# Transformer layer: gated recurrence, differential attention, mixing, seven-product feed-forward

A Trainium2 kernel in Tile, and a series of changes to it. Each change is traced through the code, then its result is given.

The kernel runs one layer over 1,088 tokens: a gated recurrence, differential attention, a mixing projection with layer norm, and a convolutional feed-forward. Operands are split into a rounded part and a remainder, and three matmuls per block on TensorE add up their products in PSUM. The up-projection forms each two-by-two block product from seven products, whose weights come from the generator `seven_weights` and whose token operands come from `split_tokens` and `seven_tokens`. Tiles rotate through tagged slots: `wraw`, `wsum`, `whi` and `wlo` for weights, `mc` and `mz` for tokens, `u` for results and `mm` for PSUM banks. Tile derives waits from reads, writes and slot releases, so a slot is rewritten only after the last reader of its earlier tile.

## The inputs

The reference program's inputs, by name, type and shape:

~~~text
x_prompt: float32 [1, 1024, 1024]
x_sample: float32 [1, 64, 1024]
cache_k: float32 [1, 1, 1024, 8, 128]
cache_v: float32 [1, 1, 1024, 8, 128]
state_hgrn: float32 [1, 1, 8, 128, 128]
state_ffn_conv: float32 [1, 1, 2, 5632]
w_in: float32 [1, 1024, 9216]
hg_lb_logits: float32 [2, 1024]
hg_norm_g: float32 [1, 128]
da_lambda_q1: float32 [1, 64]
da_lambda_k1: float32 [1, 64]
da_lambda_q2: float32 [1, 64]
da_lambda_k2: float32 [1, 64]
da_subln_g: float32 [1, 128]
w_br_hg: float32 [1, 1024, 1024]
w_br_da: float32 [1, 1024, 1024]
w_out: float32 [1, 1024, 1024]
ln1_g: float32 [1, 1024]
ln1_b: float32 [1, 1024]
w_up: float32 [1, 1024, 5632]
conv_w: float32 [1, 3, 5632]
conv_b: float32 [1, 5632]
w_down: float32 [1, 2816, 1024]
ln2_g: float32 [1, 1024]
ln2_b: float32 [1, 1024]
~~~

## The kernel

This version passes the check below. Parts that the changes do not touch are left out, as marked.

~~~python
from contextlib import ExitStack
import numpy as np
import concourse.bass as bass
import concourse.bacc as bacc
import concourse.tile as tile
from concourse import mybir
from concourse.bass_utils import run_bass_kernel_spmd
F32 = mybir.dt.float32
F32R = mybir.dt.float32r
I32 = mybir.dt.int32
AF = mybir.ActivationFunctionType
ALU = mybir.AluOpType
AX = mybir.AxisListType
PSUM = bass.MemoryType.PSUM
DRAM = bass.MemoryType.DRAM
TCK = {"schedule_with_timeline_sim": True}
P = 128
D = 1024
KT = D // P
TP = 1024
TS = 64
T = TP + TS
H = 8
DFF = 2816
NF = DFF // P
EPS = 1e-5
ALPHA = 2.0 ** 0.25
LAM_INIT = 0.2
SUBG = 1.0 - LAM_INIT
NEG = -1e30
SC = 2.0 ** -32
CHUNKS = ((0, 364), (364, 362), (726, 362))
QW = T // 4
QUARTERS = tuple((i * QW, QW) for i in range(4))
PRODUCTS = {"1": "b11", "2": "b21", "3": "b22", "4": "t4", "5": "t1", "6": "t2", "7": "t3"}
LEVELS = (64, 32, 16)
BASE = 8
GATES = (3, 1, 1, 2, 2, 2, 2, 2)
def ceil_even(n):
    return n + (n & 1)
class K:
    def __init__(self, tc, a, o, dbg=None):
        self.tc, self.nc, self.a, self.o = tc, tc.nc, a, o
        self.dbg = dbg or {}
        self.uid = 0
    def nm(self, s):
        self.uid += 1
        return f"{s}_{self.uid}"
    def load_w(self, src, kt=KT):
        nc = self.nc
        out = []
        for k0 in range(0, kt, 4):
            kn = min(4, kt - k0)
            raw = self.wtile("wraw", F32)
            nc.sync.dma_start(raw[:, :kn, :], src[:, k0:k0 + kn, :])
            out += self.split_w(raw, kn)
        return out
    def wtile(self, tag, dt):
        pools = self.wps[tag]
        i = self.wi[tag] = self.wi.get(tag, -1) + 1
        wp, wb = pools[i % len(pools)]
        return wp.tile([P, 4, P], dt, tag=tag, name=self.nm(tag), bufs=wb)
    def split_w(self, raw, kn=4):
        nc = self.nc
        hi, lo = self.wtile("whi", F32R), self.wtile("wlo", F32R)
        nc.scalar.copy(hi[:, :kn, :], raw[:, :kn, :])
        nc.vector.tensor_tensor(lo[:, :kn, :], raw[:, :kn, :], hi[:, :kn, :].bitcast(F32), ALU.subtract)
        return [(hi[:, k, :], lo[:, k, :]) for k in range(kn)]
    def seven_weights(self, w, c1, c2, early=False):
        nc = self.nc
        G = nc.gpsimd
        def load(k0, c):
            t = self.wtile("wraw", F32)
            nc.sync.dma_start(t, w[k0 * P:(k0 + 4) * P, c:c + P].rearrange("(k p) c -> p k c", p=P))
            return t
        def comb(x, y, op):
            t = self.wtile("wsum", F32)
            G.tensor_tensor(t, x, y, op)
            return t
        a11 = load(0, c1)
        yield self.split_w(a11)
        if early:
            yield self.split_w(load(4, c1))
        a21 = load(0, c2)
        s1 = comb(a21, load(4, c2), ALU.add)
        yield self.split_w(s1)
        if early:
            a11 = load(0, c1)
        s2 = comb(s1, a11, ALU.subtract)
        yield self.split_w(s2)
        a12 = load(4, c1)
        if not early:
            yield self.split_w(a12)
        yield self.split_w(comb(a11, a21, ALU.subtract))
        yield self.split_w(comb(a12, s2, ALU.subtract))
        yield self.split_w(load(4, c2))
    def split_tokens(self, out, n, z, tile):
        hi, lo = tile(n + "h"), tile(n + "l")
        self.nc.scalar.copy(hi, z)
        self.nc.vector.tensor_tensor(lo, z, hi.bitcast(F32), ALU.subtract)
        out[n] = [(hi[:, k, :], lo[:, k, :]) for k in range(4)]
    def seven_tokens(self, out, za, zb, tile, eng):
        G = self.nc.gpsimd
        (b11, b21), (b12, b22) = za, zb
        t1 = b11
        eng.tensor_tensor(t1, b12, b11, ALU.subtract)
        self.split_tokens(out, "t1", t1, tile)
        t3 = b12
        G.tensor_tensor(t3, b22, b12, ALU.subtract)
        self.split_tokens(out, "b22", b22, tile)
        t2 = b22
        eng.tensor_tensor(t2, b22, t1, ALU.subtract)
        self.split_tokens(out, "t2", t2, tile)
        self.split_tokens(out, "t3", t3, tile)
        t4 = b21
        G.tensor_tensor(t4, b21, t2, ALU.subtract)
        self.split_tokens(out, "t4", t4, tile)
        return out
    def seven_products(self, lanes, tmp, order="1562734"):
        nc = self.nc
        V, S = nc.vector, nc.scalar
        st = [{} for _ in lanes]
        for n in order:
            xn = PRODUCTS[n]
            ws = {}
            for (gen, x, put), d in zip(lanes, st):
                w = ws[gen] = ws[gen] if gen in ws else next(gen)
                bank = {"1": "A", "2": "A", "5": "C", "3": "C"}.get(n, "B")
                first = bank not in d
                if first:
                    d[bank] = self.mm.tile([P, 512], F32, tag="mm", name=self.nm("mm"))
                ps = d[bank][:, :QW]
                for k in range(4):
                    (hi, lo), (xh, xl) = w[k], x[xn][k]
                    for i, (l, r) in enumerate(((hi, xh), (hi, xl), (lo, xh))):
                        nc.tensor.matmul(ps, l, r, start=(first and k == 0 and i == 0), stop=(k == 3 and i == 2),
                                         skip_group_check=not first)
                if n in "156":
                    t = d[n] = tmp.tile([P, QW], F32, tag=f"p{n}", name=self.nm("p" + n), bufs=2)
                    if n == "1":
                        S.copy(t, ps)
                    else:
                        V.tensor_tensor(t, ps, d["1"], ALU.add)
                    continue
                row, half, other = {"2": (0, 0, None), "7": (1, 1, "5"), "3": (0, 1, "6"), "4": (1, 0, "1")}[n]
                for sl, dst in put(row, half):
                    if other is None:
                        S.copy(dst, ps[:, sl])
                    else:
                        V.tensor_tensor(dst, ps[:, sl], d[other][:, sl], ALU.add)
    def wcols(self, w, c0):
        return w[:, c0:c0 + P].rearrange("(k p) c -> p k c", p=P)
    def proj_chunk(self, pool, w, xh, xl, cw):
        nc = self.nc
        ps = pool.tile([P, 512], F32, tag="mm", name=self.nm("mm"))
        n = len(xh)
        for k in range(n):
            hi, lo = w[k]
            ops = ((hi, xh[k]), (hi, xl[k]), (lo, xh[k]))
            for i, (l, r) in enumerate(ops):
                nc.tensor.matmul(ps[:, :cw], l, r[:, :cw], start=(k == 0 and i == 0), stop=(k == n - 1 and i == 2))
        return ps[:, :cw]
    def proj(self, pool, wsrc, x, evac, w=None, chunks=CHUNKS):
        w = w or self.load_w(wsrc)
        for (c0, cw), (xh, xl) in zip(chunks, x):
            evac(c0, cw, self.proj_chunk(pool, w, xh, xl, cw))
    def setup(self, cp):
        nc, a = self.nc, self.a
        self.ident = cp.tile([P, P], F32, name="ident")
        nc.sync.dma_start(self.ident, a["c_ident"])
    def setup_params(self, cp, pp):
        nc, a = self.nc, self.a
        self.eps = cp.tile([P, 1], F32, name="eps")
        nc.gpsimd.memset(self.eps, EPS)
        self.scc = cp.tile([P, 1], F32, name="scc")
        nc.gpsimd.memset(self.scc, SC)
        self.mhalf = cp.tile([P, 1], F32, name="mhalf")
        nc.gpsimd.memset(self.mhalf, -0.5)
        self.ones_v = cp.tile([P, P], F32R, name="ones_v")
        self.ones_d = cp.tile([P, P], F32, name="ones_d")
        self.ones_1 = tmp = cp.tile([P, P], F32, name="ones_1")
# ... lines 182 to 184 left out
        self.par = cp.tile([P, 320], F32, name="par")
        with ExitStack() as es:
            sp = es.enter_context(self.tc.tile_pool(name="setup", bufs=1))
# ... lines 188 to 208 left out
            for gi, g in enumerate(groups):
                n = g[-1][2] + g[-1][1]
                t = sp.tile([P, P], F32, tag="rows", name=f"rows{gi}", bufs=4)
                for s, m, r in g:
                    nc.gpsimd.dma_start(t[r:r + m, :], s)
                ps = pp.tile([P, 512], F32, tag="x", name=f"rps{gi}")
# ... lines 215 to 221 left out
            m = sp.tile([P, 8], F32, name="lbm")
            nc.vector.tensor_tensor(m, l0, l1, ALU.max)
            e0 = sp.tile([P, 8], F32, name="lbe0")
            e1 = sp.tile([P, 8], F32, name="lbe1")
# ... lines 226 to 231 left out
            self.lb = cp.tile([P, 8], F32, name="lb")
            self.oml = cp.tile([P, 8], F32, name="oml")
# ... lines 234 to 236 left out
            self.sg8 = cp.tile([P, 1], F32, name="sg8")
            nc.vector.tensor_scalar(self.sg8, par[:, o_sg:o_sg + 1], SUBG, None, ALU.mult)
            es_ = []
            for i in (1, 2):
                q = sp.tile([P, 64], F32, name=f"lq{i}")
                k = sp.tile([P, 64], F32, name=f"lk{i}")
                nc.gpsimd.dma_start(q, a[f"da_lambda_q{i}"].partition_broadcast(P))
                nc.gpsimd.dma_start(k, a[f"da_lambda_k{i}"].partition_broadcast(P))
                pr = sp.tile([P, 64], F32, name=f"lp{i}")
                nc.vector.tensor_tensor(pr, q, k, ALU.mult)
                s = sp.tile([P, 1], F32, name=f"ls{i}")
# ... lines 248 to 250 left out
            d = sp.tile([P, 1], F32, name="lamd")
            nc.vector.tensor_tensor(d, es_[0], es_[1], ALU.subtract)
            self.nlam = cp.tile([P, 1], F32, name="nlam")
            nc.vector.tensor_scalar(self.nlam, d, LAM_INIT, -1.0, ALU.add, ALU.mult)
            nc.vector.tensor_scalar(self.nlam, self.nlam, 2.0 ** 100, -2.0 ** 100, ALU.min, ALU.max)
            self.dcf = cp.tile([P, 1], F32, name="dcf")
            nc.gpsimd.memset(self.dcf, 1.0)
            nc.vector.tensor_copy(self.dcf[64:128, :], self.nlam[64:128, :])
    def load_x(self, xps, hp, sc):
        nc, a = self.nc, self.a
        xs = [[xps[ci].tile([P, KT, cw], F32R, name=f"x{ci}{i}") for i in range(2)]
# ... lines 262 to 264 left out
        for i in range(9):
# ... lines 266 to 268 left out
            xn = hp.tile([P, D], F32, tag=tag, name=f"xn{i}", bufs=nb)
# ... lines 270 to 272 left out
            ps = sc.tile([P, KT, P], F32, tag="sc", name=f"xps{i}")
# ... lines 274 to 282 left out
    def store_x(self, gp):
        nc = self.nc
        for (c0, cw), (xh, xl) in zip(CHUNKS, self.x):
            for k in range(KT):
                t = gp.tile([P, CHUNKS[0][1]], F32, tag="gt", name=self.nm("xf"), bufs=3)
                nc.gpsimd.tensor_tensor(t[:, :cw], xh[k].bitcast(F32), xl[k].bitcast(F32), ALU.add)
                nc.sync.dma_start(self.s_x[k * P:(k + 1) * P, c0:c0 + cw], t[:, :cw])
    def to_natural(self, pp, src, dst, tag="x"):
        nc = self.nc
        for g in range(3):
            n = 4 if g < 2 else 1
            ps = pp.tile([P, 512], F32, tag=tag, name=self.nm("nat"))
            m = P if g < 2 else TS
            for i in range(n):
                c = g * 4 + i
                nc.tensor.transpose(ps[:m, i * P:(i + 1) * P], src[:, c * P:c * P + m], self.ident)
            nc.scalar.copy(dst[:m, g * 4:g * 4 + n, :], ps[:m, :n * P].rearrange("p (n e) -> p n e", e=P))
    def hgrn(self, h, mm, sc, xs, hp, w0=None):
# ... lines 301 to 303 left out
        V, S, G = nc.vector, nc.scalar, nc.gpsimd
        sg = hp.tile([P, 2, T], F32, tag="sg", name=f"sg{h}", bufs=2)
        q = hp.tile([P, T], F32, tag="q", name=f"q{h}", bufs=2)
        vT = hp.tile([P, T], F32, tag="vT", name=f"vT{h}", bufs=1)
        def ev(dst, eng):
            def f(c0, cw, ps):
                (S.copy if eng == 0 else V.tensor_copy)(dst[:, c0:c0 + cw], ps)
            return f
# ... lines 312 to 316 left out
        vn = hp.tile([P, 9, P], F32, tag="vn", name=f"vn{h}", bufs=2)
# ... lines 318 to 321 left out
        k = hp.tile([P, T], F32, tag="k", name=f"k{h}", bufs=1)
# ... lines 323 to 325 left out
        b = hp.tile([P, T], F32, tag="b", name=f"b{h}", bufs=1)
        V.tensor_tensor_scan(b, self.rst, f, 0.0, ALU.mult, ALU.add)
        att = self.att[h % 2]
        def blocks(t, B):
            n = 8 if B == P else T // B
            return t[:, :n * B].rearrange("p (n b) -> p n b", b=B)
        def lvl(B):
            hb = B // 2
            n = 8 if B == P else T // B
            X = hp.tile([P, T], F32, tag="X", name=self.nm("X"), bufs=2)
# ... lines 336 to 340 left out
            Pt = hp.tile([P, T], F32, tag="P", name=self.nm("P"), bufs=2)
# ... lines 342 to 347 left out
            ps = sc.tile([P, 512], F32, tag="sc", name=self.nm("lv"))
# ... lines 349 to 379 left out
        smp = xs.tile([P, 512], F32, tag="x", name=self.nm("smp"))
        for B in (P,) + LEVELS:
            lvl(B)
        X = hp.tile([P, T], F32, tag="X", name=self.nm("X"), bufs=2)
# ... lines 384 to 386 left out
        Qp = hp.tile([P, T], F32, tag="P", name=self.nm("Qp"), bufs=2)
# ... lines 388 to 391 left out
        for g in range(2):
            ps = sc.tile([P, 4, P], F32, tag="sc", name=self.nm("bs"))
# ... lines 394 to 399 left out
        KK = hp.tile([P, T], F32, tag="X", name=self.nm("KK"), bufs=2)
# ... lines 401 to 405 left out
        kn = hp.tile([P, 9, P], F32, tag="kn", name=f"kn{h}", bufs=1)
# ... lines 407 to 409 left out
        Qb = hp.tile([P, T], F32, tag="P", name=self.nm("Qb"), bufs=2)
        V.tensor_tensor(Qb, eb, q, ALU.mult)
        U = []
        for g in range(2):
            u = sc.tile([P, 4, P], F32, tag="sc", name=self.nm("U"))
# ... lines 415 to 417 left out
        U2 = xs.tile([P, 512], F32, tag="x", name=self.nm("U2"))
        nc.tensor.matmul(U2[:, :P], kn[:64, 8, :], vn[:64, 8, :], start=True, stop=True)
        st = hp.tile([P, 10, P], F32, tag="st", name=f"st{h}", bufs=1)
# ... lines 421 to 428 left out
        oT = hp.tile([P, T], F32, tag="oT", name=f"oT{h}", bufs=1)
        last = None
        for g in range(3):
            ops = xs.tile([P, 512], F32, tag="x", name=self.nm("o"))
# ... lines 433 to 446 left out
        sq = hp.tile([P, T], F32, tag="X", name=f"sq{h}", bufs=2)
        S.activation(sq, oT, AF.Square)
        sh = hp.tile([P, T], F32R, tag="sh", name=f"sh{h}", bufs=1)
        sl_ = hp.tile([P, T], F32R, tag="sl", name=f"sl{h}", bufs=1)
        G.tensor_copy(sh, sq)
        G.tensor_tensor(sl_, sq, sh.bitcast(F32), ALU.subtract)
        for c0, cw in CHUNKS:
            ms = xs.tile([P, 512], F32, tag="x", name=self.nm("ms"))
# ... lines 455 to 461 left out
    def gates(self, mm, gp, js):
        nc = self.nc
        for j in js:
            def ev(c0, cw, ps, j=j):
                g = gp.tile([P, CHUNKS[0][1]], F32, tag="gt", name=self.nm("gt"), bufs=3)
                nc.scalar.copy(g[:, :cw], ps)
                nc.sync.dma_start(self.s_g[j * P:(j + 1) * P, c0:c0 + cw], g[:, :cw])
            self.proj(mm, self.wcols(self.a["w_in"][0], 7168 + j * P), self.x, ev)
    def rms_out(self, av, n, m, rsc, yT, c0, dp, xs):
        nc = self.nc
        V, S, G = nc.vector, nc.scalar, nc.gpsimd
        t = dp.tile([P, n, P], F32, tag=f"rt{n}", name=self.nm("rt"), bufs=1)[:m]
        j = dp.tile([P, n, P], F32, tag=f"rj{n}", name=self.nm("rj"), bufs=1)[:m]
        s = dp.tile([P, 4, n], F32, tag=f"rs{n}", name=self.nm("rs"), bufs=2)[:m]
# ... lines 476 to 483 left out
        ps = xs.tile([P, 512], F32, tag="x", name=self.nm("yt"))
# ... lines 485 to 487 left out
    def da_prep(self, h, mm, dp):
# ... lines 489 to 491 left out
        V, S, G = nc.vector, nc.scalar, nc.gpsimd
        def ev(dst, scale=None):
            def f(c0, cw, ps):
                if scale is None:
                    S.copy(dst[:, c0:c0 + cw], ps)
                else:
                    S.mul(dst[:, c0:c0 + cw], ps, scale)
            return f
        def st(name, shape=(P, T)):
            return dp.tile(list(shape), F32, tag="st", name=f"{name}{h}", bufs=3)
        kT = st("kT")
        self.proj(mm, self.wcols(w, 5120 + c), self.x, ev(kT))
        B = []
        for hf in range(2):
            b = dp.tile([P, 2, 512], F32R, tag="B", name=self.nm("B"), bufs=4)
            kl = dp.tile([P, 512], F32R, tag="KL", name=self.nm("KL"), bufs=1)
# ... lines 508 to 515 left out
        kd2 = dp.tile([P, 2, 64], F32R, tag="kd2", name=f"kd2{h}", bufs=2)
# ... lines 517 to 524 left out
        A = [None] * 4
        for hf in (3, 2, 1, 0):
            t = dp.tile([P, 2, 2, 256], F32R, tag="A", name=self.nm("A"), bufs=5)
# ... lines 528 to 542 left out
        vn = dp.tile([P, 9, P], F32, tag="vn", name=f"dvn{h}", bufs=2)
# ... lines 544 to 546 left out
        ck = dp.tile([P, 8, P], F32, tag="ck", name=f"ck{h}", bufs=1)
        nc.sync.dma_start(ck, a["cache_k"][0, 0, :, h, :].rearrange("(c p) e -> p c e", p=P))
        cv = dp.tile([P, 8, P], F32, tag="cv", name=f"cv{h}", bufs=1)
        nc.sync.dma_start(cv, a["cache_v"][0, 0, :, h, :].rearrange("(c p) e -> p c e", p=P))
        kd = []
        for g in range(2):
            ps = mm.tile([P, 512], F32, tag="mm", name=self.nm("ckt"))
            for j in range(4):
                nc.tensor.transpose(ps[:, j * P:(j + 1) * P], ck[:, g * 4 + j, :], self.ident)
            t = dp.tile([P, 2, 512], F32R, tag="kd", name=self.nm("kd"), bufs=2)
# ... lines 557 to 561 left out
    def da_attend(self, h, prep, sc, xs, avp, dp):
        nc, o = self.nc, self.o
        c = h * P
        V, S, G = nc.vector, nc.scalar, nc.gpsimd
        A, B, vn, cv, kd, qb = prep
        yT = self.yTp.tile([P, T], F32, tag="yT", name=f"yT{h}", bufs=1)
# ... lines 568 to 570 left out
        for i in range(7, -1, -1):
            n = (i + 1) * P
            if i % n4 == n4 - 1:
                rsc = dp.tile([P, n4], F32, tag="rsc", name=self.nm("rsc"), bufs=2)
                av = avp.tile([P, n4, P], F32, tag="av", name=self.nm("av"))
            s = dp.tile([P, 6], F32, tag="sm", name=self.nm("sm"), bufs=4)
            qc = slice((i % 2) * P, (i % 2) * P + P)
            def scores(dst, m):
                for kc in range((n + 511) // 512):
                    kw = min(512, n - kc * 512)
                    for p in range(2):
                        nc.tensor.matmul(dst[:, kc * 512:kc * 512 + kw], A[i // 2][:, p, m, qc],
                                         B[kc][:, m, :kw], start=(p == 0), stop=(p == 1))
            if n > 512:
                E = []
                for m in range(2):
                    ps = sc.tile([P, 1024], F32, tag="sc", name=self.nm("s"))
# ... lines 588 to 590 left out
                    e = dp.tile([P, 1024], F32, tag="E", name=self.nm("E"), bufs=4)
                    S.activation(e[:, :n], ps[:, :n], AF.Exp, bias=s[:, m:m + 1], accum_out=s[:, 2 + m:3 + m])
                    E.append(e[:, :n])
            else:
                ps = sc.tile([P, 2, 512], F32, tag="sc", name=self.nm("s"))
# ... lines 596 to 599 left out
                e = dp.tile([P, 2, 512], F32, tag="E", name=self.nm("E"), bufs=4)
# ... lines 601 to 603 left out
                E = [e[:, 0, :n], e[:, 1, :n]]
# ... lines 605 to 608 left out
            wT = dp.tile([P, 8, P], F32, tag="wT", name=self.nm("wT"), bufs=2)
            for g in range((i + 4) // 4):
                nb = min(4, i + 1 - g * 4)
                ps = xs.tile([P, 512], F32, tag="x", name=self.nm("wt"))
# ... lines 613 to 627 left out
    def decode(self, h, prep, sc, xs, avp, dp, yT):
        nc = self.nc
        V, S, G = nc.vector, nc.scalar, nc.gpsimd
        A, B, vn, cv, kd, qb = prep
        pss = [sc.tile([P, 1024], F32, tag="sc", name=self.nm("sd")) for _ in range(2)]
# ... lines 633 to 636 left out
        s = dp.tile([P, 8], F32, tag="smd", name=self.nm("smd"), bufs=2)
# ... lines 638 to 640 left out
        E = dp.tile([P, 1024], F32, tag="E", name=self.nm("E"), bufs=4)
        E2 = dp.tile([P, 64], F32, tag="E2", name=self.nm("E2"), bufs=1)
# ... lines 643 to 647 left out
        E1 = dp.tile([P, 1024], F32, tag="E", name=self.nm("E"), bufs=4)
        E12 = dp.tile([P, 64], F32, tag="E12", name=self.nm("E12"), bufs=1)
# ... lines 650 to 653 left out
        wT = dp.tile([P, 9, 64], F32, tag="wT", name=self.nm("wTd"), bufs=2)
        ps = xs.tile([P, 512], F32, tag="x", name=self.nm("wtd"))
# ... lines 656 to 658 left out
        ps = xs.tile([P, 512], F32, tag="x", name=self.nm("wtd2"))
        nc.tensor.transpose(ps[:64, :64], E2[:64, :], self.ident[:64, :64])
        S.copy(wT[:64, 8, :], ps[:64, :64])
        av = xs.tile([P, 512], F32, tag="x", name=self.nm("avd"))
# ... lines 663 to 666 left out
    def load_parts(self, scr, pool, tag):
        nc = self.nc
        hs, ls = [], []
        for k in range(KT):
            hi = pool.tile([P, T], F32R, name=f"{tag}h{k}")
            lo = pool.tile([P, T], F32R, name=f"{tag}l{k}")
            raw = lo.bitcast(F32)
            nc.sync.dma_start(raw, scr[k * P:(k + 1) * P, :])
            nc.scalar.copy(hi, raw)
            nc.vector.tensor_tensor(lo, raw, hi.bitcast(F32), ALU.subtract)
            hs.append(hi)
            ls.append(lo)
        return [([t[:, c0:c0 + cw] for t in hs], [t[:, c0:c0 + cw] for t in ls]) for c0, cw in QUARTERS]
    def layer_norm(self, z, cw, og, ob, pp, lp, last=False):
        nc = self.nc
        V, S, G = nc.vector, nc.scalar, nc.gpsimd
        def lt(tag, bufs):
            return lp.tile([P, cw], F32, tag=tag, name=self.nm(tag), bufs=bufs)
        mean = pp.tile([P, 512], F32, tag="mm", name=self.nm("mean"))
        if last:
            for j in range(KT):
                nc.tensor.matmul(mean[:, :cw], self.ones_d, z[j], start=(j == 0), stop=(j == KT - 1))
        else:
            acc = lt("acc", 2)
            V.tensor_tensor(acc, z[0], z[1], ALU.add)
            for j in range(2, KT):
                V.tensor_tensor(acc, acc, z[j], ALU.add)
            nc.tensor.matmul(mean[:, :cw], self.ones_d, acc, start=True, stop=True)
        blocks = [(b, min(P, cw - b)) for b in range(0, cw, P)]
        var = pp.tile([P, 512], F32, tag="mm", name=self.nm("var"))
        sums = [None, None]
        for j in range(KT):
            V.tensor_tensor(z[j], z[j], mean[:, :cw], ALU.subtract)
            i = j % 2 if last else 0
            if sums[i] is None:
                sums[i] = lt("acc", 2)
                S.activation(sums[i], z[j], AF.Square)
                continue
            sq = lt("sq", 3)
            S.activation(sq, z[j], AF.Square)
            (V if i else G).tensor_tensor(sums[i], sums[i], sq, ALU.add)
        sums = [x for x in sums if x is not None]
        for i, (b, n) in enumerate(blocks):
            for j, x in enumerate(sums):
                nc.tensor.matmul(var[:n, i:i + 1], x[:, b:b + n], self.ones_d[:, 0:1], start=(j == 0),
                                 stop=(j == len(sums) - 1))
        rs = lp.tile([P, 2, 3], F32, tag="rs", name=self.nm("rs"), bufs=2)
        rb = pp.tile([P, 512], F32, tag="mm", name=self.nm("rb"))
        full = cw // P
        for n, i0, i1 in ((P, 0, full), (cw % P, full, len(blocks))):
            if i0 < i1:
                V.tensor_scalar(rs[:n, 0, i0:i1], var[:n, i0:i1], EPS, None, ALU.add)
                G.tensor_tensor(rs[:n, 1, i0:i1], rs[:n, 0, i0:i1], self.mhalf[:n].to_broadcast([n, i1 - i0]),
                                ALU.pow)
        for i, (b, n) in enumerate(blocks):
            dg = lp.tile([P, P], F32, tag="dg", name=self.nm("dg"), bufs=2)
            V.tensor_scalar(dg[:n, :n], self.ident[:n, :n], rs[:n, 1, i:i + 1], None, ALU.mult)
            nc.tensor.matmul(rb[:, b:b + n], self.ones_1[:n, :], dg[:n, :n], start=True, stop=True)
        for j in range(KT):
            g, b = self.par[:, og + j:og + j + 1], self.par[:, ob + j:ob + j + 1]
            V.scalar_tensor_tensor(z[j], z[j], g, rb[:, :cw], ALU.mult, ALU.mult)
            S.activation(z[j], z[j], AF.Identity, bias=b)
    def run(self, stop=99):
        tc, nc, a, o = self.tc, self.nc, self.a, self.o
        V, S, G = nc.vector, nc.scalar, nc.gpsimd
        top = ExitStack()
        with top:
            dr = top.enter_context(tc.tile_pool(name="scr", bufs=1, space=DRAM))
            def scratch(name, rows):
                if name in self.dbg:
                    return self.dbg[name]
                return dr.tile([rows, T], F32, name=name)
# ... lines 739 to 745 left out
            cp = top.enter_context(tc.tile_pool(name="const", bufs=1))
            self.setup(cp)
            self.wi = {}
            w1 = (top.enter_context(tc.tile_pool(name="w", bufs=1)), 3)
            self.wps = {k: [w1] for k in ("wraw", "whi", "wlo")}
            gx = ExitStack()
            gp = gx.enter_context(tc.tile_pool(name="gp", bufs=2))
            ex = ExitStack()
            xp = [ex.enter_context(tc.tile_pool(name=f"xT{i}", bufs=1)) for i in range(len(CHUNKS))]
            if True:
                with ExitStack() as es:
                    hp = es.enter_context(tc.tile_pool(name="hg", bufs=1, side="right", reuse_waits="tile"))
                    mm = es.enter_context(tc.tile_pool(name="mm_h", bufs=3, space=PSUM))
                    with tc.tile_pool(name="xps", bufs=2, space=PSUM) as xps, \
                            tc.tile_pool(name="rps", bufs=1, space=PSUM) as rps:
                        w0 = self.load_x(xp, hp, xps)
                        self.setup_params(cp, rps)
                    sc = es.enter_context(tc.tile_pool(name="sc_h", bufs=3, space=PSUM, reuse_waits="tile"))
                    xs = es.enter_context(tc.tile_pool(name="x_h", bufs=2, space=PSUM, reuse_waits="tile"))
                    self.rst = hp.tile([P, T], F32, name="rst")
                    G.memset(self.rst, 1.0)
                    G.memset(self.rst.rearrange("p (n b) -> p n b", b=TS)[:, 0::2, 0:1], 0.0)
                    self.lv = hp.tile([P, 128], I32, name="lv")
                    nc.sync.dma_start(self.lv, a["c_lv"])
                    self.bm = hp.tile([P, P], I32, name="bm")
                    nc.sync.dma_start(self.bm, a["c_base"])
                    self.att = []
                    for i in range(2):
                        t = hp.tile([P, 9, P], F32, name=f"att{i}")
# ... lines 775 to 780 left out
            mm = top.enter_context(tc.tile_pool(name="mm_d", bufs=2, space=PSUM, reuse_waits="tile"))
            es, pes = ExitStack(), ExitStack()
            sc = pes.enter_context(tc.tile_pool(name="sc_d", bufs=2, space=PSUM, reuse_waits="tile"))
            xs = pes.enter_context(tc.tile_pool(name="x_d", bufs=1, space=PSUM, reuse_waits="tile"))
            avp = pes.enter_context(tc.tile_pool(name="av_d", bufs=1, space=PSUM, reuse_waits="tile"))
            self.yTp = es.enter_context(tc.tile_pool(name="yT", bufs=1, side="right", reuse_waits="tile"))
            dp = es.enter_context(tc.tile_pool(name="da", bufs=1, side="right", reuse_waits="tile"))
            self.last_av = None
            self.qbd = []
            for i in range(2):
                t = dp.tile([P, 2, P], F32R, name=f"qbd{i}")
# ... lines 792 to 813 left out
            w2 = top.enter_context(tc.tile_pool(name="w2", bufs=1, side="right", reuse_waits="tile"))
# ... lines 815 to 817 left out
            self.mm = top.enter_context(tc.tile_pool(name="mm_m", bufs=6, space=PSUM, reuse_waits="tile"))
# ... lines 819 to 823 left out
    def br_hg(self, mm, gp):
        nc, a = self.nc, self.a
        V, S = nc.vector, nc.scalar
        CW = CHUNKS[0][1]
        with ExitStack() as es:
            ys = [es.enter_context(self.tc.tile_pool(name=f"yh{i}", bufs=1, reuse_waits="tile")) for i in range(2)]
            yp = es.enter_context(self.tc.tile_pool(name="gb", bufs=2, reuse_waits="tile"))
            own, w = self.wps, self.wps["wraw"]
            more = w * 3 + [(es.enter_context(self.tc.tile_pool(name="w1", bufs=1, reuse_waits="tile")), 1)]
            self.wps = {k: more for k in own}
            for ci, (c0, cw) in enumerate(CHUNKS):
                hs, ls = [], []
                for k in range(KT):
                    hi = ys[ci % 2].tile([P, CW], F32R, tag=f"h{k}", name=self.nm("yhh"))
                    lo = ys[ci % 2].tile([P, CW], F32R, tag=f"l{k}", name=self.nm("yhl"))
# ... lines 839 to 844 left out
                for j in range(KT):
                    if j % 4 == 0:
                        g = yp.tile([P, 4, CW], F32, tag="gb", name=self.nm("gb"), bufs=2)
# ... lines 848 to 851 left out
                    t = gp.tile([P, CW], F32, tag="gt", name=self.nm("t"), bufs=3)
# ... lines 853 to 855 left out
    def mix(self):
        tc, nc, a, o = self.tc, self.nc, self.a, self.o
        V, S, G = nc.vector, nc.scalar, nc.gpsimd
# ... lines 859 to 862 left out
        lp = ms.enter_context(tc.tile_pool(name="lp", bufs=2, **right))
        ydp = ydx.enter_context(tc.tile_pool(name="yd", bufs=1, **right))
        def small(tag):
            return lp.tile([P, QW], F32, tag=tag, name=self.nm(tag), bufs=2)
        yd = self.load_parts(self.s_yd, ydp, "yd")
        m1 = self.hx.enter_context(tc.tile_pool(name="m", bufs=1, reuse_waits="tile"))
        def m1t(name, dt=F32R):
            return m1.tile([P, 4, QW], dt, tag="mc", name=self.nm(name), bufs=16)
        mh = [[m1t(f"mh{q}"), m1t(f"mh{q}")] for q in range(4)]
        ml = [[m1t(f"ml{q}"), m1t(f"ml{q}")] for q in range(4)]
        for j in range(KT):
            def ev(c0, cw, ps, j=j):
                q = c0 // QW
                g, b, t = small("g"), small("b"), small("t")
                nc.sync.dma_start(g, self.s_g[(8 + j) * P:(9 + j) * P, c0:c0 + cw])
                S.activation(g, g, AF.Sigmoid)
                nc.sync.dma_start(b, self.s_a[j * P:(j + 1) * P, c0:c0 + cw])
                V.tensor_tensor(t, ps, g, ALU.mult)
                V.tensor_tensor(t, t, b, ALU.add)
                h = mh[q][j // 4][:, j % 4, :]
                S.copy(h, t)
                V.tensor_tensor(ml[q][j // 4][:, j % 4, :], t, h.bitcast(F32), ALU.subtract)
            self.proj(mm, self.wcols(a["w_br_da"][0], j * P), yd, ev, chunks=QUARTERS)
        ydx.close()
        ms.close()
        m2 = self.hx.enter_context(tc.tile_pool(name="m2", bufs=1, reuse_waits="tile"))
        def m2t(name, dt=F32R, tag="mc"):
            return m2.tile([P, 4, QW], dt, tag=tag, name=self.nm(name), bufs=10 if tag == "mc" else 4)
        self.a0p = self.a0x.enter_context(tc.tile_pool(name="act0", bufs=1, **right))
        self.up = self.ux.enter_context(tc.tile_pool(name="up", bufs=1, **right))
        lx = ExitStack()
        lp = lx.enter_context(tc.tile_pool(name="ln", bufs=2, **right))
        self.xop = []
        pairs = ((0, 2), (1, 3))
        zs = [[[m2t(f"z{q}", F32, tag) for _ in range(2)] for q in qs] for qs, tag in zip(pairs, ("mc", "mz"))]
        for pi, (qs, zz) in enumerate(zip(pairs, zs)):
            for j in range(KT):
                w = self.load_w(self.wcols(a["w_out"][0], j * P))
                for q, z in zip(qs, zz):
                    c0 = q * QW
                    ps = self.proj_chunk(mm, w, [mh[q][k // 4][:, k % 4, :] for k in range(KT)],
                                         [ml[q][k // 4][:, k % 4, :] for k in range(KT)], QW)
                    xr = small("g")
                    nc.sync.dma_start(xr, self.s_x[j * P:(j + 1) * P, c0:c0 + QW])
                    V.scalar_tensor_tensor(z[j // 4][:, j % 4, :], xr, ALPHA, ps, ALU.mult, ALU.add)
            n = [0]
            def optile(name):
                n[0] += 1
                if n[0] <= 8:
                    return m1t(name)
                return m2t(name, tag="mz" if pi == 1 and n[0] > 12 else "mc")
            ops = {}
            for q, z in zip(qs, zz):
                c0 = q * QW
                self.layer_norm([z[k // 4][:, k % 4, :] for k in range(KT)], QW, self.o_l1g, self.o_l1b, lnp, lp,
                                pi == 1)
                for i in range(2):
                    S.dma_start(self.s_r.rearrange("(i k p) t -> i p k t", i=2, p=P)[i, :, :, c0:c0 + QW], z[i])
                if q < 2:
                    self.split_tokens(ops, "b11", z[0], optile)
                    self.split_tokens(ops, "b21", z[1], optile)
            self.xop.append(self.seven_tokens(ops, zz[0], zz[1], optile, V if pi else G))
        lx.close()
    def ffn(self):
        tc, nc, a, o = self.tc, self.nc, self.a, self.o
        V, S, G = nc.vector, nc.scalar, nc.gpsimd
        par = self.par
        DCH = ((0, 256), (256, 288), (544, 288), (832, 256))
        C0, DW = 256, 288
        KEEP = NF - 2
        mm, lnp = self.mm, self.lnp
        cst = self.a0p.tile([P, 4, 44], F32, name="cst")
        a0h = {f: self.a0p.tile([P, C0], F32R, name=f"a0h{f}") for f in range(KEEP, NF)}
        a0l = {f: self.a0p.tile([P, C0], F32R, name=f"a0l{f}") for f in range(KEEP, NF)}
        up = self.up
        cp = self.ux.enter_context(tc.tile_pool(name="upc", bufs=1, side="right", reuse_waits="tile"))
        W = T + 4
        def new_u(f):
            u = up.tile([P, 2, W], F32, tag="u", name=self.nm("u"), bufs=2)
            for i in range(2):
                j = f + i * NF
                G.memset(u[:, i, 0:2], 0.0)
                for r in range(2):
                    G.tensor_copy(u[:, i, TP + 2 + r:TP + 3 + r],
                                  par[:, self.o_st + r * 44 + j:self.o_st + r * 44 + j + 1])
            return u
        def put(u, c):
            def f(row, half):
                t0 = (2 * half + c) * QW
                for s0, s1, off in ((0, TP, 2), (TP, T, 4)):
                    b, e = max(s0, t0), min(s1, t0 + QW)
                    if b < e:
                        yield slice(b - t0, e - t0), u[:, row, b + off:e + off]
            return f
        def weights(f, early=False):
            return self.seven_weights(a["w_up"][0], f * P, (f + NF) * P, early)
        def conv(f, u):
            c = []
            for i in range(2):
                j = f + i * NF
                G.tensor_copy(cst[:, 0:2, j], u[:, i, TP:TP + 2])
                G.tensor_copy(cst[:, 2:4, j], u[:, i, W - 2:W])
                t = cp.tile([P, W], F32, tag="c", name=self.nm("c"), bufs=2)
                S.activation(t[:, :W - 2], u[:, i, :W - 2], AF.Identity,
                             bias=par[:, self.o_cb + j:self.o_cb + j + 1],
                             scale=par[:, self.o_w0 + j:self.o_w0 + j + 1])
                V.scalar_tensor_tensor(t[:, :W - 2], u[:, i, 1:W - 1], par[:, self.o_w1 + j:self.o_w1 + j + 1],
                                       t[:, :W - 2], ALU.mult, ALU.add)
                V.scalar_tensor_tensor(t[:, :W - 2], u[:, i, 2:W], par[:, self.o_w2 + j:self.o_w2 + j + 1],
                                       t[:, :W - 2], ALU.mult, ALU.add)
                c.append(t)
            val, gate = c
            S.activation(gate[:, :W - 2], gate[:, :W - 2], AF.Silu)
            V.tensor_tensor(val[:, :W - 2], val[:, :W - 2], gate[:, :W - 2], ALU.mult)
            if f >= KEEP:
                S.copy(a0h[f], val[:, :C0])
                V.tensor_tensor(a0l[f], val[:, :C0], a0h[f].bitcast(F32), ALU.subtract)
            row = slice(f * P, (f + 1) * P)
            nc.sync.dma_start(self.s_act[row, 0:TP], val[:, 0:TP])
            nc.sync.dma_start(self.s_act[row, TP:T], val[:, TP + 2:W - 2])
        us = [new_u(f) for f in range(2)]
        for c in range(2):
            self.seven_products([(weights(f, c == 1), self.xop[c], put(us[f], c)) for f in range(2)], up,
                                "1256734" if c else "1562734")
        for f in range(2):
            conv(f, us[f])
        for f in range(2, NF):
            u, w = new_u(f), weights(f)
            self.seven_products([(w, self.xop[c], put(u, c)) for c in range(2)], up)
            conv(f, u)
        self.ux.close()
        self.hx.close()
        dx = ExitStack()
        ap = dx.enter_context(tc.tile_pool(name="act", bufs=1, reuse_waits="tile"))
        ft = dx.enter_context(tc.tile_pool(name="ft", bufs=1, side="right", reuse_waits="tile"))
        for i, name in ((0, "conv_prompt"), (2, "conv_sample")):
            ps = lnp.tile([P, 512], F32, tag="mm", name=self.nm("cst"))
            nc.tensor.transpose(ps[:88, :P], cst[:, i:i + 2, :].rearrange("p r j -> p (r j)"), self.ident)
            t = ft.tile([P, P], F32, tag="cso", name=self.nm("cso"), bufs=2)
            V.tensor_copy(t[:88], ps[:88, :P])
            nc.sync.dma_start(o[name][0, 0].rearrange("r (j p) -> (r j) p", p=P), t[:88])
        gb = ft.tile([P, 2, D], F32, name="gb2")
        for i, name in enumerate(("ln2_g", "ln2_b")):
            nc.sync.dma_start(gb[:, i], a[name].partition_broadcast(P))
        wd = a["w_down"][0]
        for ci, (c0, cw) in enumerate(DCH):
            ah, al = [], []
            for f in range(NF):
                if ci == 0 and f >= KEEP:
                    hi, lo = a0h[f], a0l[f]
                else:
                    raw = ap.tile([P, DW], F32, tag="araw", name=self.nm("araw"), bufs=8)
                    nc.sync.dma_start(raw[:, :cw], self.s_act[f * P:(f + 1) * P, c0:c0 + cw])
                    hi = ap.tile([P, DW], F32R, tag="ah", name=self.nm("ah"), bufs=NF + 8)
                    lo = ap.tile([P, DW], F32R, tag="al", name=self.nm("al"), bufs=NF + 8)
                    S.copy(hi[:, :cw], raw[:, :cw])
                    V.tensor_tensor(lo[:, :cw], raw[:, :cw], hi[:, :cw].bitcast(F32), ALU.subtract)
                ah.append(hi)
                al.append(lo)
            rows = [(r, min(P, cw - r)) for r in range(0, cw, P)]
            zn = [ft.tile([P, D], F32, tag="zn", name=self.nm("zn"), bufs=4) for _ in rows]
            sm = ft.tile([P, 3, 12], F32, tag="sm", name=self.nm("sm"), bufs=2)
            for j in range(KT):
                ps = mm.tile([P, 512], F32, tag="mm", name=self.nm("mm"))
# ... lines 1027 to 1035 left out
                hr = ft.tile([P, DW], F32, tag="hr", name=self.nm("hr"), bufs=2)
                nc.sync.dma_start(hr[:, :cw], self.s_r[j * P:(j + 1) * P, c0:c0 + cw])
                z = ft.tile([P, DW], F32, tag="z", name=self.nm("z2"), bufs=2)
                V.scalar_tensor_tensor(z[:, :cw], hr[:, :cw], ALPHA, ps[:, :cw], ALU.mult, ALU.add)
                ps = lnp.tile([P, 3, P], F32, tag="mm", name=self.nm("yt"))
# ... lines 1041 to 1044 left out
            for i, (r, n) in enumerate(rows):
# ... lines 1046 to 1048 left out
                sq = ft.tile([P, D], F32, tag="sq", name=self.nm("sq"), bufs=1)
# ... lines 1050 to 1052 left out
                yo = ft.tile([P, D], F32, tag="yo", name=self.nm("yo"), bufs=2)[:n]
# ... lines 1054 to 1062 left out
_INS = ["x_prompt", "x_sample", "cache_k", "cache_v", "state_hgrn", "state_ffn_conv", "w_in", "hg_lb_logits",
        "hg_norm_g", "da_lambda_q1", "da_lambda_k1", "da_lambda_q2", "da_lambda_k2", "da_subln_g", "w_br_hg",
        "w_br_da", "w_out", "ln1_g", "ln1_b", "w_up", "conv_w", "conv_b", "w_down", "ln2_g", "ln2_b"]
_OUTS = [("y_prompt", (1, TP, D)), ("y_sample", (1, TS, D)), ("k_prompt", (1, 1, TP, H, P)),
# ... lines 1067 to 1069 left out
def constants():
    s = np.arange(P)[:, None]
    lv = []
    for B in LEVELS[1:]:
        col = np.arange(64)[None, :] // (B // 2)
        lv.append((s // B == col) & (s % B < B // 2))
    t = np.arange(P)[None, :]
    return {"c_ident": np.eye(P, dtype=np.float32), "c_lv": np.concatenate(lv, 1).astype(np.int32),
            "c_base": ((s // BASE == t // BASE) & (s <= t)).astype(np.int32)}
def kernel(**inputs):
    nc = bacc.Bacc("TRN2", target_bir_lowering=False, num_devices=1)
    arrays = {n: np.ascontiguousarray(inputs[n]) for n in _INS}
    arrays.update(constants())
    a = {n: nc.dram_tensor(n, v.shape, mybir.dt.from_np(v.dtype), kind="ExternalInput").ap()
         for n, v in arrays.items()}
    o = {n: nc.dram_tensor("out_" + n, s, F32, kind="ExternalOutput").ap() for n, s in _OUTS}
    with tile.TileContext(nc, **TCK) as tc:
        K(tc, a, o).run()
    r = run_bass_kernel_spmd(nc, [arrays], core_ids=[0])
    return tuple(r.results[0]["out_" + n] for n, _ in _OUTS)
~~~

## The check

Each version is built for the chip and then run in the instruction-level simulator with its race detector on. The run must end, and the outputs must be finite and agree with the reference within bounds. A version can fail by a data race (a PSUM bank conflict among them), a semaphore race, a deadlock, NaN or inf, wrong values, a read of memory that it has not written, or a refusal by the build. The simulator fills memory that was never written with NaN and refuses most reads of bytes that still belong to an earlier tile. Tile gives a tile its slot at its first write; tiles of one tag take their slots in the order in which the code first writes them, while other ready work may be reordered; a deadlock over slots is found when the kernel is built.

## Change 1, to the kernel above

~~~diff
--- before.py
+++ after.py
@@ -982,8 +982,7 @@
             nc.sync.dma_start(self.s_act[row, TP:T], val[:, TP + 2:W - 2])
         us = [new_u(f) for f in range(2)]
         for c in range(2):
-            self.seven_products([(weights(f, c == 1), self.xop[c], put(us[f], c)) for f in range(2)], up,
-                                "1256734" if c else "1562734")
+            self.seven_products([(weights(f), self.xop[c], put(us[f], c)) for f in range(2)], up)
         for f in range(2):
             conv(f, us[f])
         for f in range(2, NF):
@@ -1011,7 +1010,7 @@
                 if ci == 0 and f >= KEEP:
                     hi, lo = a0h[f], a0l[f]
                 else:
-                    raw = ap.tile([P, DW], F32, tag="araw", name=self.nm("araw"), bufs=8)
+                    raw = ap.tile([P, DW], F32, tag="araw", name=self.nm("araw"), bufs=3)
                     nc.sync.dma_start(raw[:, :cw], self.s_act[f * P:(f + 1) * P, c0:c0 + cw])
                     hi = ap.tile([P, DW], F32R, tag="ah", name=self.nm("ah"), bufs=NF + 8)
                     lo = ap.tile([P, DW], F32R, tag="al", name=self.nm("al"), bufs=NF + 8)
~~~

The change makes the first two `f` blocks take their weights and products in the default order for both values of `c`, and gives `araw` three slots in place of eight. Two things are to be checked: whether the `wraw` and `wsum` slots cover the tiles two generators keep live in that order, and whether each `araw` tile's readers can finish before its slot is rewritten.

The default order `"1562734"` meets the yields in step: `a11`, `s1`, `s2`, `a12`, the two later combinations, and the last load. Before `comb(a11, a21, ALU.subtract)` each generator loads `a11`, `a21` and a `load(4, c2)` that the `s1` comb releases, so four blocks stay held. The `a12` loads come next. If a pool has no slot left for one of them, that comb releases one, and it reads blocks already loaded. In `wsum`, `s1` dies at `s2`, `s2` lives until the last comb, and the difference dies at its split, which waits on its own comb and on the `whi` and `wlo` tiles ahead of it, those of the `a12` splits among them. No release needs a later tile that waits for that same release. Trip `c == 0` of the kernel, where `c == 1` is false, already sends this exact sequence through these slots.

Each `raw` has one DMA writer and two readers, `S.copy` into `hi` and `V.tensor_tensor` into `lo`. Those tags have `NF + 8`, or 30, slots, and a chunk takes at most 22. Neither reader needs a later `raw`, so three `araw` slots rotate, and only waiting can grow.

Verdict: it passes the check.

Result: the version passed the check.

## Change 2, to the kernel above

~~~diff
--- before.py
+++ after.py
@@ -677,15 +677,17 @@
             hs.append(hi)
             ls.append(lo)
         return [([t[:, c0:c0 + cw] for t in hs], [t[:, c0:c0 + cw] for t in ls]) for c0, cw in QUARTERS]
-    def layer_norm(self, z, cw, og, ob, pp, lp, last=False):
+    def layer_norm(self, z, cw, og, ob, pp, lp, last=False, mp=None):
         nc = self.nc
         V, S, G = nc.vector, nc.scalar, nc.gpsimd
         def lt(tag, bufs):
             return lp.tile([P, cw], F32, tag=tag, name=self.nm(tag), bufs=bufs)
-        mean = pp.tile([P, 512], F32, tag="mm", name=self.nm("mean"))
+        ahead = 2000
+        mean = (mp or pp).tile([P, 512], F32, tag="mm", name=self.nm("mean"))
         if last:
-            for j in range(KT):
-                nc.tensor.matmul(mean[:, :cw], self.ones_d, z[j], start=(j == 0), stop=(j == KT - 1))
+            with self.tc.high_priority(offset=ahead):
+                for j in range(KT):
+                    nc.tensor.matmul(mean[:, :cw], self.ones_d, z[j], start=(j == 0), stop=(j == KT - 1))
         else:
             acc = lt("acc", 2)
             V.tensor_tensor(acc, z[0], z[1], ALU.add)
~~~

The change issues the `mean` matmuls of `layer_norm` at raised priority when `last` is set, and adds an optional pool argument `mp` for `mean`. Two things are to be checked: whether the `mm` slots behind `mean`, `var` and `rb` can always be released under the new order, and whether each `mean` matmul reads `z[j]` between its projection write and its in-place subtraction.

No printed call passes `mp`, so `mean` still comes from `pp`, and its tag is still first written in the order `mean`, `var`, `rb` for one quarter, then for the next. Priority reorders ready work, not the first writes of one tag. `mean` is released by eight subtractions that need only `mean` and `z[j]`. `var` is released by the `V.tensor_scalar` reads into `rs`. `rb` is released by the `V.scalar_tensor_tensor` calls, which read `z[j]`, `g` and `rb`. No release needs a later tile of the tag, so even one slot would turn over.

Each matmul reads `z[j]`, written by the projection's `V.scalar_tensor_tensor`; Tile records that dependency, and priority does not remove it. Every subtraction reads `mean[:, :cw]`, which is complete only after the matmul with `j == KT - 1`. All eight reads of `z` therefore precede the first in-place write. `mean` is 512 fp32 wide, one whole bank, so its `start=(j == 0)` clears no other group's bits, as the Trainium skill's PSUM page describes.

Verdict: it passes the check.

Result: the version passed the check.

## Change 3, on top of change 1

~~~diff
--- before.py
+++ after.py
@@ -32,7 +32,7 @@
 CHUNKS = ((0, 364), (364, 362), (726, 362))
 QW = T // 4
 QUARTERS = tuple((i * QW, QW) for i in range(4))
-PRODUCTS = {"1": "b11", "2": "b21", "3": "b22", "4": "t4", "5": "t1", "6": "t2", "7": "t3"}
+PRODUCTS = (("1", "b11"), ("5", "t1"), ("6", "t2"), ("2", "b21"), ("7", "t3"), ("3", "b22"), ("4", "t4"))
 LEVELS = (64, 32, 16)
 BASE = 8
 GATES = (3, 1, 1, 2, 2, 2, 2, 2)
@@ -66,7 +66,7 @@
         nc.scalar.copy(hi[:, :kn, :], raw[:, :kn, :])
         nc.vector.tensor_tensor(lo[:, :kn, :], raw[:, :kn, :], hi[:, :kn, :].bitcast(F32), ALU.subtract)
         return [(hi[:, k, :], lo[:, k, :]) for k in range(kn)]
-    def seven_weights(self, w, c1, c2, early=False):
+    def seven_weights(self, w, c1, c2):
         nc = self.nc
         G = nc.gpsimd
         def load(k0, c):
@@ -79,49 +79,47 @@
             return t
         a11 = load(0, c1)
         yield self.split_w(a11)
-        if early:
-            yield self.split_w(load(4, c1))
         a21 = load(0, c2)
         s1 = comb(a21, load(4, c2), ALU.add)
         yield self.split_w(s1)
-        if early:
-            a11 = load(0, c1)
         s2 = comb(s1, a11, ALU.subtract)
         yield self.split_w(s2)
         a12 = load(4, c1)
-        if not early:
-            yield self.split_w(a12)
+        yield self.split_w(a12)
         yield self.split_w(comb(a11, a21, ALU.subtract))
         yield self.split_w(comb(a12, s2, ALU.subtract))
         yield self.split_w(load(4, c2))
-    def split_tokens(self, out, n, z, tile):
-        hi, lo = tile(n + "h"), tile(n + "l")
-        self.nc.scalar.copy(hi, z)
-        self.nc.vector.tensor_tensor(lo, z, hi.bitcast(F32), ALU.subtract)
-        out[n] = [(hi[:, k, :], lo[:, k, :]) for k in range(4)]
-    def seven_tokens(self, out, za, zb, tile, eng):
-        G = self.nc.gpsimd
+    def seven_tokens(self, za, zb, tile):
+        nc = self.nc
+        V, S, G = nc.vector, nc.scalar, nc.gpsimd
         (b11, b21), (b12, b22) = za, zb
+        out = {}
+        def split(n, z, eng=V):
+            hi, lo = tile(n + "h"), tile(n + "l")
+            S.copy(hi, z)
+            eng.tensor_tensor(lo, z, hi.bitcast(F32), ALU.subtract)
+            out[n] = [(hi[:, k, :], lo[:, k, :]) for k in range(4)]
+        split("b11", b11)
         t1 = b11
-        eng.tensor_tensor(t1, b12, b11, ALU.subtract)
-        self.split_tokens(out, "t1", t1, tile)
+        G.tensor_tensor(t1, b12, b11, ALU.subtract)
+        split("t1", t1)
+        split("b22", b22)
         t3 = b12
         G.tensor_tensor(t3, b22, b12, ALU.subtract)
-        self.split_tokens(out, "b22", b22, tile)
         t2 = b22
-        eng.tensor_tensor(t2, b22, t1, ALU.subtract)
-        self.split_tokens(out, "t2", t2, tile)
-        self.split_tokens(out, "t3", t3, tile)
+        G.tensor_tensor(t2, b22, t1, ALU.subtract)
+        split("t2", t2)
+        split("b21", b21)
+        split("t3", t3)
         t4 = b21
         G.tensor_tensor(t4, b21, t2, ALU.subtract)
-        self.split_tokens(out, "t4", t4, tile)
+        split("t4", t4)
         return out
-    def seven_products(self, lanes, tmp, order="1562734"):
+    def seven_products(self, lanes, tmp):
         nc = self.nc
         V, S = nc.vector, nc.scalar
         st = [{} for _ in lanes]
-        for n in order:
-            xn = PRODUCTS[n]
+        for n, xn in PRODUCTS:
             ws = {}
             for (gen, x, put), d in zip(lanes, st):
                 w = ws[gen] = ws[gen] if gen in ws else next(gen)
@@ -905,23 +903,19 @@
                     xr = small("g")
                     nc.sync.dma_start(xr, self.s_x[j * P:(j + 1) * P, c0:c0 + QW])
                     V.scalar_tensor_tensor(z[j // 4][:, j % 4, :], xr, ALPHA, ps, ALU.mult, ALU.add)
+            for q, z in zip(qs, zz):
+                c0 = q * QW
+                self.layer_norm([z[k // 4][:, k % 4, :] for k in range(KT)], QW, self.o_l1g, self.o_l1b, lnp, lp,
+                                pi == 1)
+                for i in range(2):
+                    S.dma_start(self.s_r.rearrange("(i k p) t -> i p k t", i=2, p=P)[i, :, :, c0:c0 + QW], z[i])
             n = [0]
             def optile(name):
                 n[0] += 1
                 if n[0] <= 8:
                     return m1t(name)
                 return m2t(name, tag="mz" if pi == 1 and n[0] > 12 else "mc")
-            ops = {}
-            for q, z in zip(qs, zz):
-                c0 = q * QW
-                self.layer_norm([z[k // 4][:, k % 4, :] for k in range(KT)], QW, self.o_l1g, self.o_l1b, lnp, lp,
-                                pi == 1)
-                for i in range(2):
-                    S.dma_start(self.s_r.rearrange("(i k p) t -> i p k t", i=2, p=P)[i, :, :, c0:c0 + QW], z[i])
-                if q < 2:
-                    self.split_tokens(ops, "b11", z[0], optile)
-                    self.split_tokens(ops, "b21", z[1], optile)
-            self.xop.append(self.seven_tokens(ops, zz[0], zz[1], optile, V if pi else G))
+            self.xop.append(self.seven_tokens(zz[0], zz[1], optile))
         lx.close()
     def ffn(self):
         tc, nc, a, o = self.tc, self.nc, self.a, self.o
@@ -954,8 +948,8 @@
                     if b < e:
                         yield slice(b - t0, e - t0), u[:, row, b + off:e + off]
             return f
-        def weights(f, early=False):
-            return self.seven_weights(a["w_up"][0], f * P, (f + NF) * P, early)
+        def weights(f):
+            return self.seven_weights(a["w_up"][0], f * P, (f + NF) * P)
         def conv(f, u):
             c = []
             for i in range(2):
~~~

The change moves all token splits into `seven_tokens` after both `layer_norm` calls, puts its combinations on `nc.gpsimd`, and removes the `early` and `order` options. Two things are to be checked: whether every `split` reads its tile before an in-place combination overwrites it, and whether the `m1t` and `m2t` slots can be released in the order in which `optile` now asks for them.

`split("b11", b11)` stands before the write to `t1`, which is `b11`. `t3` overwrites `b12` after `t1` has read it. `t2` overwrites `b22` after `split("b22", b22)` and `t3` have read it. `t4` overwrites `b21` after `split("b21", b21)`. Tile orders each overwrite behind those reads and behind the `s_r` store, so every split sees its own value.

A pair asks `optile` for 14 tiles. The first eight go to `m1`, whose 16 slots hold the `mh` and `ml` tiles; each pair's projections free the eight of its two quarters. In `m2`, `mc` has 10 slots: pair 0 fills four with `z` and six with split tiles. Pair 1 takes four more, for `b21` and `t3`, out of the slots of pair 0's `z`, all dead after its `seven_tokens`. Its last two, for `t4`, use `mz`, where four `z` tiles sit. By then `t1` has had its split and `t2`, and `t3` its split, so two `mz` slots are free. No request waits on itself.

Verdict: it passes the check.

Result: the version passed the check.
